# A change to a kernel

A Trainium2 kernel in raw Bass. Each change is traced through the code before it is run; then its result is given, and at the end why.

## The inputs

From the reference program:

~~~python
D_MODEL = 1024
BATCH = 1
SEQ = 1024
DEPTH = 2
GRID_W = 64
CTX_LEN = 256
ROPE_THETA = 10000.0
Q_BLOCK = 128
EPS = 1e-6
HALF_WIDTH = D_MODEL // 2
A_HEAD_DIM = 64
A_HEADS = HALF_WIDTH // A_HEAD_DIM
A_KV_HEADS = 2
A_WIDTH = A_HEADS * A_HEAD_DIM
A_KV_WIDTH = A_KV_HEADS * A_HEAD_DIM
B_HEAD_DIM = 128
B_HEADS = HALF_WIDTH // B_HEAD_DIM
B_WIDTH = B_HEADS * B_HEAD_DIM
B_CONV = 3
B_CHUNK = 128
IN_EVEN = A_WIDTH + 2 * A_KV_WIDTH + 4 * B_WIDTH + 4 * B_HEADS
MIX_EVEN = A_WIDTH + B_WIDTH
C_HEAD_DIM = 64
C_V_DIM = 2 * C_HEAD_DIM
C_HEADS = HALF_WIDTH // C_V_DIM
C_WIDTH = C_HEADS * C_V_DIM
D_HEADS = 4
D_Q_LORA = 256
D_KV_LORA = 128
D_NOPE = 64
D_ROPE = 32
D_V_DIM = HALF_WIDTH // D_HEADS
D_WIDTH = D_HEADS * D_V_DIM
IN_ODD = 3 * C_WIDTH + D_Q_LORA + D_KV_LORA + D_ROPE
MIX_ODD = C_WIDTH + D_WIDTH
N_EXPERTS = 32
N_GROUPS = 4
TOP_K = 2
D_EXPERT = 512
MOE_BLOCK = 128
kernel_name = "hybrid_gqa_mlstm_diffattn_mla_moe_prefix_dit"
~~~

The reference program's inputs, by name, type and shape:

~~~text
x: float32 [1, 1024, 1024]
c: float32 [1, 1024]
ctx: float32 [1, 256, 1024]
c_ctx: float32 [1024]
w_ada: float32 [2, 1024, 6144]
b_ada: float32 [2, 6144]
g_mix: float32 [2, 1024]
g_ffn: float32 [2, 1024]
e_w_in: float32 [1, 1024, 2832]
e_w_out: float32 [1, 1024, 1024]
e_g_q: float32 [1, 64]
e_g_k: float32 [1, 64]
e_conv_w: float32 [1, 3, 1024]
e_conv_b: float32 [1, 1024]
e_b_gates: float32 [1, 16]
e_g_h: float32 [1, 512]
o_w_in: float32 [1, 1024, 1952]
o_w_out: float32 [1, 1024, 1024]
o_g_qc: float32 [1, 64]
o_g_kc: float32 [1, 64]
o_lam: float32 [1, 4, 64]
o_g_sub: float32 [1, 128]
o_g_cq: float32 [1, 256]
o_w_uq: float32 [1, 256, 384]
o_g_ckv: float32 [1, 128]
o_w_ukv: float32 [1, 128, 768]
o_g_qd: float32 [1, 96]
o_g_kd: float32 [1, 96]
w_router: float32 [1024, 32]
b_router: float32 [32]
w1: float32 [2, 32, 1024, 512]
w3: float32 [2, 32, 1024, 512]
w2: float32 [2, 32, 512, 1024]
~~~

## The kernel

This version passes the check below. Parts that the changes do not touch are left out, as marked.

~~~python
import math
from contextlib import ExitStack
import numpy as np
import concourse.bass as bass
from concourse import mybir
F32 = mybir.dt.float32
I32 = mybir.dt.int32
U32 = mybir.dt.uint32
F32R = mybir.dt.float32r
ALU = mybir.AluOpType
ACT = mybir.ActivationFunctionType
AX = mybir.AxisListType
P = 128
D = 1024
KD = D // P
SEQ, CTX = 1024, 256
T = SEQ + CTX
NT, NTC = T // P, CTX // P
NTL = NT - NTC
PAIRS = NT // 2
GRID_W = 64
EPS = 1e-6
AH, AD, AKV = 8, 64, 2
BH, BD = 4, 128
AW, AKW, BW = AH * AD, AKV * AD, BH * BD
IN_EVEN = AW + 2 * AKW + 4 * BW + 4 * BH
CH, CD, CV = 4, 64, 128
# ... lines 28 to 32 left out
NE, NG, DE = 32, 4, 512
# ... lines 34 to 37 left out
AHEAD = 4
LISTW = MAXB + 2 * AHEAD
YB = -(-(MAXB + AHEAD - 1) * UNIT // P)
RING = 20
CHUNKS = 6
FIXED = 2
EARLY_SLOTS = 8
# ... lines 45 to 49 left out
class Count:
    def __init__(self, nc, name):
        self.sem, self.base, self.k = nc.alloc_semaphore(name), 0, 0
    def up(self, k=1):
        self.k += k
        return self.sem, k
    def now(self):
        return self.sem, self.base + self.k
    def but(self, n):
        return self.sem, self.base + self.k - n
    def turn(self, i, per):
        if i is None:
            return
        self.start = self.base + self.k if not hasattr(self, "start") or self.start is None else self.start
        self.base, self.k, self.per = self.start + i * per, 0, per
    def turned(self, turns):
        assert self.k == self.per, (self.k, self.per)
        self.base, self.k, self.start = self.start + turns * self.per, 0, None
# ... lines 68 to 93 left out
RSTD_1, RSTD_N = 6, 8
COLS_A = 96
COL_C, COL_CC, COL_GMIX, COL_GFFN, COL_CW, COL_CB = 0, 8, 16, 32, 48, 72
COLS_B = 80
V_SH1, V_SC1, V_G1, V_SH2, V_SC2, V_G2 = range(6)
NCHUNK = 2 * 6 * D // 512
EARLY = 2 * D // 512
LAST = range(NCHUNK - 8, NCHUNK)
# ... lines 102 to 114 left out
def ada_load(eng, A, q, dst, done):
    layer, col = q // (NCHUNK // 2), q % (NCHUNK // 2) * 512
# ... lines 117 to 126 left out
def modulation(nc, g, A, L):
    with nc.cleanup_on_exit():
        last = nc.alloc_sbuf_tensor("wa_last", [P, KD * 512], F32)
        zT, qT = (ap[:, :, :].rearrange("p a t -> p (a t)") for ap in (L.zT, L.qT))
# ... lines 131 to 133 left out
        th = nc.alloc_sbuf_tensor("th", [P, 2 * KD], F32)
# ... lines 135 to 141 left out
        turned, tanh_done, silu_done, picked = (nc.alloc_semaphore(n) for n in ("turned", "tanh_done", "silu_done", "picked"))
        x_sq = nc.alloc_semaphore("mod_x_sq")
        mod_mm, row_out, mod_turned = (nc.alloc_semaphore("mod_" + n) for n in ("mm", "row_out", "turned"))
        c = Count(nc, "dve_step")
        with nc.Block() as block:
# ... lines 147 to 160 left out
            def _(pe):
# ... lines 162 to 167 left out
                def turn(q):
                    pe.wait_ge(row_out, q + 1)
                    ada_turn(pe, L, ps_mt, 4 * q, mrow[:, q % 2, :], mod_turned)
# ... lines 171 to 199 left out
            def _(dve):
                dve.memset(L.cs[:, :, :], 0.0).then_inc(*c.up())
                dve.wait_ge(turned, 1)
# ... lines 203 to 205 left out
                dve.wait_ge(*c.now())
                dve.tensor_tensor(L.pick[:, :], L.pick[:, :], g.ident[:, 64:66], ALU.add).then_inc(*c.up())
                dve.wait_ge(*c.now())
                dve.tensor_tensor(L.pick[:, :], L.pick[:, :], g.ident[:, 96:98], ALU.add).then_inc(picked, 1)
                taps = lambda ap, a: ap.rearrange("p (w k) -> p w k", k=8)[:, :, a:a + 4]
                for a, scale in ((0, 0.5 * BD ** -0.5), (4, 0.5)):
                    dve.tensor_scalar(taps(L.halfw[:, :], a), taps(g.cols[:, COL_CW:COL_CW + 32], a), scale, None, ALU.mult).then_inc(*c.up())
                dve.wait_ge(tanh_done, 1)
                dve.scalar_tensor_tensor(out=th[:, :], in0=th[:, :], scalar=1.0, in1=g.cols[:, 0:2 * KD], op0=ALU.add, op1=ALU.mult).then_inc(*c.up())
                dve.wait_ge(*c.now())
                dve.tensor_scalar(L.cs[:, :, 0:2], th[:, :].rearrange("p (a k) -> p k a", a=2), 0.5, None, ALU.mult).then_inc(silu_done, 1)
                for h in range(2):
# ... lines 218 to 220 left out
                    dve.wait_ge(*c.now())
                    dve.tensor_scalar(L.x[:, h, :], L.x[:, h, :], L.xs[:, h, 2:3], None, ALU.mult).then_inc(*c.up())
                dve.wait_ge(mod_turned, EARLY)
                dve.tensor_tensor(g.mod[:, 0:4 * EARLY, :], ps_mt[:, 0:8 * EARLY].rearrange("p (a w) -> p a w", w=2),
                                  L.ba[:, 0:4 * EARLY].unsqueeze(2).to_broadcast([P, 4 * EARLY, 2]), ALU.add).then_inc(*c.up())
                dve.wait_ge(*c.now())
                ada_gain(dve, g, 0, 0).then_inc(*c.up())
def head_norm_rope(dve, c, g, S, n, hd, gain, rope, src, dst):
    x3 = src.rearrange("p (n d) -> p n d", n=n)
    sq3, nrm3 = S.sq[:, 0:n * hd].rearrange("p (n d) -> p n d", n=n), S.nrm[:, 0:n * hd].rearrange("p (n d) -> p n d", n=n)
    dve.wait_ge(*c.now())
    dve.tensor_tensor(sq3, x3, x3, ALU.mult).then_inc(*c.up())
    dve.wait_ge(*c.now())
    dve.tensor_reduce(S.ss[:, 0:n], sq3, AX.X, ALU.add).then_inc(*c.up())
    dve.wait_ge(*c.now())
    dve.tensor_scalar(S.ss[:, 0:n], S.ss[:, 0:n], 1.0 / hd, EPS, ALU.mult, ALU.add).then_inc(*c.up())
    rstd(dve, c, S.r[:, 0:n], S.ss[:, 0:n], S.s1[:, 0:n], S.s2[:, 0:n])
    dve.wait_ge(*c.now())
    dve.tensor_tensor(nrm3, x3, S.r[:, 0:n].unsqueeze(2).to_broadcast([P, n, hd]), ALU.mult).then_inc(*c.up())
    dve.wait_ge(*c.now())
    gained = nrm3 if rope else dst.rearrange("p (n d) -> p n d", n=n)
    dve.tensor_tensor(gained, nrm3, gain, ALU.mult).then_inc(*c.up())
HEAD_NORM_N = 3 + RSTD_N + 2
def rope_pairs(dve, c, S, x3, out3, cos, sin):
    a, b = S.ra[:, 0:x3.shape[1], 0:cos.shape[2]], S.rb[:, 0:x3.shape[1], 0:cos.shape[2]]
    for first, second, op, at in ((cos, sin, ALU.subtract, 0), (sin, cos, ALU.add, 1)):
        dve.wait_ge(*c.now())
        dve.tensor_tensor(a, x3[:, :, 0::2], first, ALU.mult).then_inc(*c.up())
        dve.tensor_tensor(b, x3[:, :, 1::2], second, ALU.mult).then_inc(*c.up())
        dve.wait_ge(*c.now())
        dve.tensor_tensor(out3[:, :, at::2], a, b, op).then_inc(*c.up())
ROPE_N = 6
# ... lines 253 to 264 left out
def place_of(i, h):
    final = isinstance(i, int) and i == PAIRS - 1
    first = isinstance(i, int) and i == 0 and h == 0
    return first, final, final and h == 1, (i, 0) if h else (i - 1, 1), (i + 1, 0) if h else (i, 1)
# ... lines 269 to 275 left out
def even_project(nc, g, A, L):
    QK = AW + AKW
    Z0, V0 = W_Z, W_V
    with nc.cleanup_on_exit():
        w, x = L.w, L.x
        hT = nc.alloc_sbuf_tensor("hT", [P, 2, KD, P], F32)
# ... lines 282 to 291 stand in the diff
        S.s1 = nc.alloc_sbuf_tensor("hn_s1", [P, 16], F32)
        S.s2 = nc.alloc_sbuf_tensor("hn_s2", [P, 16], F32)
        xs = L.xs
        gqk = nc.alloc_sbuf_tensor("gqk", [P, AH + AKV, AD], F32)
        ps_ab = nc.alloc_psum_tensor("ps_ab", [P, 2, 2, 512], F32)
        ps_r = nc.alloc_psum_tensor("ps_r", [P, 4, 512], F32)
        def s(name):
            return nc.alloc_semaphore("ep_" + name)
# ... lines 300 to 303 left out
        z_done, z_act, z_dve = s("z_done"), s("z_act"), s("z_dve")
# ... lines 305 to 307 left out
        slabs = L.zT[:, :, T - 512:T]
        acc, acc_pool = (L.qT[:, n, T - 512:T] for n in range(2))
        product = [L.qT[:, 2, T - 512:T], L.qT[:, 3, T - 512:T], L.kT[:, T - 512:T],
                   L.v[:, NT - 512 // AKW:NT, :].rearrange("p t n -> p (t n)")]
        slab_in = [s("slab_in0"), s("slab_in1")]
        used_dve = [s("used_dve0"), s("used_dve1")]
# ... lines 314 to 319 stand in the diff
            def _(sp):
                def x_load(n):
                    sp.wait_ge(t_done, 2 * n + 2)
                    sp.dma_start(x[:, n % 2, :], A["x"][0, n * P:(n + 1) * P, :]).then_inc(x_in[n % 2], 16)
                def slab_load(n, half):
# ... lines 325 to 329 left out
                    layer, col = (EARLY + n) // (NCHUNK // 2), (EARLY + n) % (NCHUNK // 2) * 512
                    sp.dma_start(slabs[:, 4 * half:4 * half + 4, :],
                                 A["w_ada"][layer, half * 512:(half + 1) * 512, col:col + 512].rearrange("(k p) n -> p k n", p=P)).then_inc(slab_in[half], 16)
# ... lines 333 to 353 left out
            def _(pool):
# ... lines 355 to 365 left out
                for part in range(4):
                    pool.dma_start(rows[:, :, part * 256:(part + 1) * 256],
                                   zeros[:, :].unsqueeze(1).to_broadcast([P, YB, 256])).then_inc(filled, 16)
                pool.wait_ge(filled, 64)
            @block.tensor
            def _(pe):
# ... lines 372 to 405 left out
                def turn_qk(i, h):
# ... lines 407 to 409 left out
                    to = h
                    if place_of(i, h)[2]:
                        to = 0
                        pe.wait_ge(qt_act, i * 2 + h)
                        pe.wait_ge(qt_dve, i * 2 + h)
                    else:
                        pe.wait_ge(z_act, i * 4 + 2 * h + 2)
                        pe.wait_ge(z_dve, i * 2 + h + 1)
                    for j in range(4):
                        pe.transpose(ps_ab[:, to, 0, j * P:(j + 1) * P], qkr[:, j * P:(j + 1) * P], g.ident)
                    pe.transpose(ps_ab[:, to, 1, 0:P], qkr[:, AW:AW + P], g.ident).then_inc(qt_done, 1)
                def tile(i, h):
                    first, final, last, before, after = place_of(i, h)
                    rows(i, h, (0, 1))
                    if not first:
                        turn_qk(*before)
                    rows(i, h, (2,))
                    if not last:
                        transposes(*after)
                    rows(i, h, (3,))
                    if last:
                        channels(i, h, (0,))
                        turn_qk(i, h)
                        channels(i, h, (1,))
                    else:
                        channels(i, h)
# ... lines 436 to 438 left out
            def _(act):
                act.sem_inc(r_act, 3)
                def squares(i, h):
                    act.wait_ge(x_in[h], i * 16 + 16)
                    if not isinstance(i, int) or i > 0:
                        act.wait_ge(z_dve, i * 2 + h - 1)
# ... lines 445 to 453 left out
                def rows_out(i, h):
                    act.wait_ge(r_done, i * 8 + 4 * h + 1)
                    act.wait_ge(qk_ready, i * 2 + h + 1)
                    act.copy(qk[:, 0:AW].rearrange("p (h k d) -> p k h d", k=AKV, d=AD),
                             ps_r[:, 0, :].rearrange("p (k h d) -> p k h d", k=AKV, d=AD)).then_inc(r_act, 1)
# ... lines 459 to 462 left out
                def gate_out(i, h):
                    act.wait_ge(r_done, i * 8 + 4 * h + 4)
                    act.activation(vo[:, BW:2 * BW], ps_r[:, 3, :], ACT.Tanh, scale=0.5).then_inc(r_act, 1)
                    act.wait_ge(r_act, i * 6 + 3 * h + 6)
                    act.dma_start(g.vo_dram[bass.ds(i * 256 + h * P, P), :], vo[:, :]).then_inc(vo_out, 16)
                def channels_out(i, h, halves=(0, 1)):
                    if is_tile(i, h, FREED):
                        for half in range(2):
                            act.wait_ge(used_dve[half], SUMMED)
                    for half in halves:
                        act.wait_ge(z_done, i * 4 + 2 * h + half + 1)
                        for cc in range(4 * half, 4 * half + 4):
                            m = act.activation(L.zT[:, cc, bass.ds(i * 256 + h * P, P)], ps_ab[:, h, half, (cc % 4) * P:(cc % 4) * P + P], ACT.Identity,
                                               scale=L.halfw[:, cc + 8:cc + 9], bias=L.halfw[:, cc + 24:cc + 25])
                        m.then_inc(z_act, 1)
                def q_out(i, h):
                    if is_tile(i, h, FREED):
                        act.wait_ge(dve_st, 16 * SUMMED)
                        act.wait_ge(pool_st, 16 * SUMMED)
# ... lines 482 to 487 stand in the diff
                        if half:
                            act.wait_ge(product_added, n * 7 + max(k - 4, 1))
                        elif not (isinstance(n, int) and n == 0):
                            act.wait_ge(product_added, n * 7 - 3 + k)
                        act.activation(product[k % 4], slabs[:, k, :], ACT.Copy, scale=L.cs[:, k, 1:2]).then_inc(product_made, 1)
                act.sem_inc(vo_out, 16)
                act.sem_inc(qk_ready, 1)
                def tile(i, h):
                    first, final, last, before, after = place_of(i, h)
                    sums, n = has_sums(i, h), i * 4 + 2 * h
                    if sums and not first:
                        weighed(n, 0)
                    rows_out(i, h)
                    if not first:
                        q_out(*before)
                    if sums and not first:
                        weighed(n, 1)
                    v_out(i, h)
                    if not last:
                        modulate(*after)
                    gate_out(i, h)
                    if sums:
                        for half in range(2):
                            weighed(n if first else n + 1, half)
                    if last:
                        channels_out(i, h, (0,))
                        q_out(i, h)
                        channels_out(i, h, (1,))
                    else:
                        channels_out(i, h)
                    if first:
                        for half in range(2):
# ... lines 520 to 533 stand in the diff
            @block.vector
            def _(dve):
                dve.sem_inc(r_dve, 1)
                def normalise(i, h):
# ... lines 538 to 540 left out
                    dve.wait_ge(*c.now())
# ... lines 542 to 548 left out
                def rows_out(i, h):
                    dve.wait_ge(r_done, i * 8 + 4 * h + 2)
                    if is_tile(i, h, FREED):
                        dve.wait_ge(product_added, 7 * SUMMED)
                    dve.tensor_copy(qk[:, AW:QK], ps_r[:, 1, 0:AKW]).then_inc(*c.up())
                    dve.tensor_copy(L.v[:, bass.ds(i * 2 + h, 1), :], ps_r[:, 1, AKW:2 * AKW].unsqueeze(1)).then_inc(*c.up())
# ... lines 555 to 560 stand in the diff
                    n3 = S.nrm[:, :].rearrange("p (n d) -> p n d", d=AD)
                    o3 = qkr[:, :].rearrange("p (n d) -> p n d", d=AD)
                    cos = g.rope[:, bass.ds(i * 2 + h, 1), 0:32].to_broadcast([P, AH + AKV, 32])
                    sin = g.rope[:, bass.ds(i * 2 + h, 1), 32:64].to_broadcast([P, AH + AKV, 32])
                    rope_pairs(dve, c, S, n3, o3, cos, sin)
                    dve.wait_ge(*c.now())
                    dve.sem_inc(qk_ready, 1)
                def channels_out(i, h, halves=(0, 1)):
                    at = i * 256 + h * P
                    for half in halves:
                        dve.wait_ge(z_act, i * 4 + 2 * h + half + 1)
                        edge = ps_ab[:, h, half, :].rearrange("p (a n) -> p a n", n=P)
                        for end, col in enumerate((0, P - 1)):
                            dve.tensor_copy(L.edges[:, end, 4 * half:4 * half + 4, bass.ds(i * 2 + h, 1)], edge[:, :, col:col + 1])
                        for cc in range(4 * half, 4 * half + 4):
                            z, raw = L.zT[:, cc, bass.ds(at + 1, P - 1)], ps_ab[:, h, half, (cc % 4) * P:(cc % 4) * P + P - 1]
                            m = dve.scalar_tensor_tensor(out=z, in0=raw, scalar=L.halfw[:, cc:cc + 1], in1=z, op0=ALU.mult, op1=ALU.add)
                        m.then_inc(*c.up())
                        dve.wait_ge(*c.now())
                        for cc in range(4 * half, 4 * half + 4):
                            z, raw = L.zT[:, cc, bass.ds(at, P - 1)], ps_ab[:, h, half, (cc % 4) * P + 1:(cc % 4) * P + P]
# ... lines 582 to 587 stand in the diff
                        if half == 0 and not (isinstance(n, int) and n == 0):
                            dve.wait_ge(dve_st, n * 16)
                        for k in range(4 * half, 4 * half + 4):
# ... lines 591 to 593 left out
                            else:
                                dve.wait_ge(*c.now())
                                m = dve.scalar_tensor_tensor(out=acc, in0=slabs[:, k, :], scalar=by, in1=acc, op0=ALU.mult, op1=ALU.add)
                            m.then_inc(*c.up())
                        dve.wait_ge(*c.now())
                        dve.sem_inc(used_dve[half], 1)
                def k_out(i, h):
                    dve.wait_ge(qt_done, i * 2 + h + 2)
                    dve.tensor_copy(L.kT[:, bass.ds(i * 256 + h * P, P)], ps_ab[:, 0 if place_of(i, h)[2] else h, 1, 0:P]).then_inc(qt_dve, 1)
# ... lines 603 to 610 stand in the diff
                    norm_rope(i, h)
                    if not last:
                        modulate(*after)
                    if sums:
                        summed(n if first else n + 1)
                    if last:
                        channels_out(i, h, (0,))
                        k_out(i, h)
                        channels_out(i, h, (1,))
                    else:
# ... lines 621 to 626 stand in the diff
                modulate(0, 0)
# ... lines 628 to 642 stand in the diff
    NC = 64
    def s(name):
        return nc.alloc_semaphore("ml_" + name)
    with nc.cleanup_on_exit():
# ... lines 647 to 649 left out
        cur = nc.alloc_sbuf_tensor("ml_cur", [P, 4, 4, BH], F32)
        m_row = nc.alloc_sbuf_tensor("ml_m_row", [1, 4, P], F32)
        m_col = nc.alloc_sbuf_tensor("ml_m_col", [P, 4], F32)
        halfw, edges = L.halfw, L.edges
        sel = nc.alloc_sbuf_tensor("ml_sel", [P, 2, 32], F32)
        arena = nc.alloc_sbuf_tensor("ml_arena", [P, 4 * T], F32)
        spare = nc.alloc_sbuf_tensor("ml_spare", [P, 4 * 2 * BH * P], F32)
        bc = [room[:, 2 * n * BH * P:2 * (n + 1) * BH * P].rearrange("p (n f) -> p n f", n=2) for room in (spare, arena) for n in range(2)]
        row_dram = nc.dram_tensor("ml_rows", (2, 2, NC, P), F32, kind="Internal").ap()
        staging = nc.alloc_sbuf_tensor("ml_staging", [P, 4, 4, BH, P], F32)
        qs, ks, qa, tm = (staging[:, :, n, :, :] for n in range(4))
        units = [(4 * n, 4 * n + 4) for n in range(SUMMED // 4)]
# ... lines 662 to 668 stand in the diff
        wa.append(arena[:, 0:KD * 512].rearrange("p (k n) -> p k n", n=512))
        assert LATE == len(wa)
        wt = nc.alloc_sbuf_tensor("ml_wt", [P, 2, BH, P], F32)
        mrow = wt[:, :, :, :].rearrange("p d h t -> p d (h t)")
        C = nc.alloc_sbuf_tensor("ml_C", [P, 2, BH, P + 4], F32)
        dn = nc.alloc_sbuf_tensor("ml_dn", [P, 3, BH], F32)
# ... lines 675 to 679 left out
        joined, t_out, z_out, sel_in, blank = s("joined"), s("t_out"), s("z_out"), s("sel_in"), s("blank")
# ... lines 681 to 696 left out
        def turns(eng, body):
# ... lines 698 to 705 left out
        with nc.Block() as block:
            @block.sync
            def _(sp):
# ... lines 709 to 714 left out
                def rows_in(b, step):
                    d, row = b % 2, step * 4 + 4 * (b // 2)
                    for n in range(2):
                        src = row_dram[n, d:d + 1, bass.ds(row, BH), :].rearrange("d r t -> d (r t)")
                        sp.dma_start(bc[b][:, n, :], src.to_broadcast([P, BH * P])).then_inc(loaded[b], 16)
# ... lines 720 to 738 left out
                turns(sp, body)
            @block.gpsimd
            def _(pool):
# ... lines 742 to 746 left out
                    pool.memset(sel[:, kind, kind:kind + 1], 1.0).then_inc(sel_in, 1)
                pool.memset(C[:, :, :, :], 0.0).then_inc(cleared, 1)
# ... lines 749 to 755 stand in the diff
                        for d in range(2):
                            b, tile = 2 * par + d, tiles(par)[d]
# ... lines 758 to 763 left out
                            pool.tensor_copy(cur[:, b, :, :], cols4[:, :, bass.ds(step * 4 + 4 * par + d * NC, BH)]).then_inc(staged, 1)
                            q = L.zT[:, 0:4, bass.ds(tile * P, P)]
                            pool.tensor_copy(qs[:, b, :, :], q).then_inc(staged, 1)
                            pool.tensor_copy(ks[:, b, :, :], L.zT[:, 4:8, bass.ds(tile * P, P)]).then_inc(staged, 1)
                            pool.tensor_tensor(tm[:, b, :, :], g.consts[:, (4 + d) * P:(5 + d) * P].unsqueeze(1).to_broadcast([P, BH, P]),
# ... lines 769 to 772 left out
            def _(pe):
# ... lines 774 to 782 left out
                def turn(n):
                    pe.wait_ge(ada_row, n + 1)
                    each = g.ident.rearrange("p (j w) -> p j w", w=32)[:, :, 0:2]
                    for m in range(4):
                        at = 32 * n + m * 8
                        mm = pe.matmul(ps_n[:, 0, at:at + 8], mrow[:, n % 2, m * P:(m + 1) * P], each, start=True, stop=True)
                    mm.then_inc(ada_turned, 1)
# ... lines 790 to 809 left out
                pe.matmul(ps_s[:, 1, 0:P], g.ident[:, 0:1].to_broadcast([P, P]), ai_col, start=True, stop=True).then_inc(gp, 1)
# ... lines 811 to 825 left out
                def body(it, step, tiles):
                    for b in range(4):
# ... lines 828 to 843 left out
                        for h in range(BH):
# ... lines 845 to 851 left out
            def _(act):
                act.sem_inc(w_ready, 4)
                act.sem_inc(kg_ready, 2)
                def ada_out(n):
                    act.wait_ge(ada_mm, n + 1)
                    if n >= 2:
# ... lines 858 to 866 stand in the diff
                act.activation(g_col, a_col, ACT.Ln, bias=g.ones[:, 0:1]).then_inc(gate_ln, 1)
                act.wait_ge(joined, 1)
                gate(0)
                gate(1)
                ada_out(0)
                act.wait_ge(gd, 6)
                act.activation(ai_row, mx_row, ACT.Exp, scale=-1.0, bias=m_col[:, 1:2]).then_inc(ga, 1)
                act.activation(g_row, a_row, ACT.Exp, bias=m_col[:, 2:3]).then_inc(ga, 1)
# ... lines 875 to 884 stand in the diff
                    for b in range(4):
                        d, u = b % 2, it * 4 + b
                        act.wait_ge(staged, u * 5 + 25)
                        act.wait_ge(sw_ready, u + 1)
                        for h in range(BH):
# ... lines 890 to 893 left out
                        for h in range(BH):
                            w = act.activation(kg[:, d, h, :], ps_k[:, 0, h * P:(h + 1) * P], ACT.Copy, scale=cur[:, b, 1, h:h + 1])
                        w.then_inc(kg_ready, 1)
                turns(act, body)
            @block.vector
            def _(dve):
                def own():
# ... lines 901 to 907 stand in the diff
                for dst, at in ((ig, 0), (dec, 4)):
                    v = [dst[:, d * NC:d * NC + 40].rearrange("p (s h) -> p s h", h=BH) for d in range(2)]
                    dve.tensor_copy(v[0], L.gates[:, :, at:at + 4]).then_inc(*c.up())
                    dve.tensor_copy(v[1][:, 0:2, :], L.gates[:, 1::-1, at + 8:at + 12]).then_inc(*c.up())
                    dve.tensor_copy(v[1][:, 2:10, :], L.gates[:, 9:1:-1, at + 8:at + 12]).then_inc(*c.up())
# ... lines 913 to 925 stand in the diff
                dve.scalar_tensor_tensor(out=lf, in0=dec, scalar=0.0, in1=g_col, op0=ALU.min, op1=ALU.subtract).then_inc(lf_ready, 1)
                dve.wait_ge(gp, 1)
# ... lines 928 to 937 left out
                last, top, m, tmp = (m_row[0:1, n, :].rearrange("o (d r) -> o d r", d=2) for n in range(4))
                for st in range(9):
                    a, b = slice(st * 4, st * 4 + 4), slice(st * 4 + 4, st * 4 + 8)
# ... lines 941 to 943 left out
                    dve.tensor_tensor(m[:, :, b], tmp[:, :, a], last[:, :, a], ALU.add).then_inc(*c.up())
# ... lines 945 to 956 left out
                gated(0)
# ... lines 958 to 962 left out
                gated(1)
                dve.wait_ge(gp, 7)
                dve.tensor_copy(dec[:, 0:NC], ps_s[:, 0, 0:NC]).then_inc(*c.up())
                dve.tensor_copy(dec[:, NC:P], ps_s[:, 1, NC:P]).then_inc(*c.up())
# ... lines 967 to 974 stand in the diff
                dve.sem_inc(c_out, 4)
                dve.wait_ge(ada_turned, LATE)
                for a, b in units:
                    to = slice(4 * (EARLY + a), 4 * (EARLY + b))
                    dve.tensor_tensor(g.mod[:, to, :].rearrange("p (j m) w -> p j m w", m=4), ps_n[:, 0, 8 * a:8 * b].rearrange("p (m j w) -> p j m w", m=4, w=2),
                                      L.ba[:, to].rearrange("p (j m) -> p j m", m=4).unsqueeze(3).to_broadcast([P, b - a, 4, 2]), ALU.add).then_inc(ada_done, 1)
# ... lines 981 to 1024 left out
def even_attend(nc, g, A, L):
    NJ = AH // AKV
# ... lines 1027 to 1059 left out
    def s(name):
        return nc.alloc_semaphore("ea_" + name)
    with nc.cleanup_on_exit():
# ... lines 1063 to 1068 left out
        rb = nc.alloc_sbuf_tensor("ea_rb", [P, 2, NJ * P], F32)
# ... lines 1070 to 1079 left out
        def turned(eng, group):
            who, value = turn_of[group]
            eng.wait_ge(t_act if who == "act" else t_dve, value)
# ... lines 1083 to 1085 left out
        with nc.Block() as block:
            @block.sync
            def _(sp):
# ... lines 1089 to 1091 left out
                for n, (j, k) in enumerate(slabs):
# ... lines 1093 to 1097 left out
                    layer, col = LAST[j] // (NCHUNK // 2), LAST[j] % (NCHUNK // 2) * 512
# ... lines 1099 to 1115 left out
            def _(pe):
# ... lines 1117 to 1126 left out
                def turn(n, i):
                    t, j = pairs[n]
                    group = group_of[n, i]
                    if i == 0:
                        pe.wait_ge(e_done, 2 * n + 2)
                    if group >= BANKS:
                        turned(pe, group - BANKS)
                    for m in range(4):
                        kt, kv = 2 * i + m // 2, m % 2
                        mm = pe.transpose(ps_t[:, group % BANKS, m * P:(m + 1) * P], sx[n % 3][:, kv, kt * P:(kt + 1) * P], g.ident)
                    mm.then_inc(t_done, 1)
# ... lines 1138 to 1276 left out
def mix_out(nc, g, A, layer, M, R):
    tag = f"mo{layer}_"
    HW = 512
    def s(name):
        return nc.alloc_semaphore(tag + name)
# ... lines 1282 to 1284 left out
    for _, kind in tiles:
# ... lines 1286 to 1289 left out
    with nc.cleanup_on_exit():
# ... lines 1291 to 1299 left out
        ss, rs, s1, s2 = (nc.alloc_sbuf_tensor(tag + n, [P, nh], F32) for n in ("ss", "rs", "s1", "s2"))
# ... lines 1301 to 1326 left out
        with nc.Block() as block:
# ... lines 1328 to 1361 left out
            def _(pool):
                def own():
                    pool.wait_ge(*pc.now())
                for n, (tile, kind) in enumerate(tiles):
# ... lines 1366 to 1371 left out
                    last = pool.tensor_tensor(r3, r3, M.gain, ALU.mult)
                    if M.gate is not None:
# ... lines 1374 to 1377 left out
                        last = pool.tensor_tensor(r, r, M.gate[:, n, :], ALU.mult)
# ... lines 1379 to 1521 left out
            def _(dve):
# ... lines 1523 to 1568 left out
                if M.late:
                    dve.wait_ge(ada_added, len(M.late) // 4)
                    scale, gain = 48 + V_SC2 * KD, COL_GFFN + KD
# ... lines 1572 to 1583 left out
    M.gate = L.qT[:, :, :].rearrange("p a t -> p (a t)").rearrange("p (n d) -> p n d", d=BW)
    M.gate_rows = g.vo_dram[:, BW:2 * BW].rearrange("(t p) n -> p t n", p=P)
    M.room = L.zT[:, 4:8, :].rearrange("p a t -> p (a t)")
    M.turned = lambda t, k: L.catT[:, k, t * P:(t + 1) * P]
# ... lines 1588 to 1601 left out
def odd_front(nc, g, A, L, R):
# ... lines 1603 to 1608 left out
    def s(name):
        return nc.alloc_semaphore("of_" + name)
    with nc.cleanup_on_exit():
# ... lines 1612 to 1618 left out
        ra = nc.alloc_sbuf_tensor("of_ra", [P, 2 * CH * 2, CD // 2], F32)
        rb = nc.alloc_sbuf_tensor("of_rb", [P, 2 * CH * 2, CD // 2], F32)
        zl = nc.alloc_sbuf_tensor("of_zl", [P, LZ + DR], F32)
        zj = g.bc["e_g_h"][:, 0:LZ]
        zT = nc.alloc_sbuf_tensor("of_zT", [P, 3, P], F32)
        qk2 = nc.alloc_sbuf_tensor("of_qk2", [P, 2 * DH, DK], F32)
        qkr2 = nc.alloc_sbuf_tensor("of_qkr2", [P, 2 * DH, P], F32)
# ... lines 1626 to 1644 left out
        with nc.Block() as block:
# ... lines 1646 to 1741 left out
                def up(n):
                    pe.wait_ge(zt_out, n + 1)
                    pe.wait_ge(out["l"], n + 1)
                    pe.wait_ge(out["k"], n + 1)
                    if n:
                        pe.wait_ge(lt_out, n)
                    else:
                        pe.wait_ge(up_in, 16)
                        pe.wait_ge(w_in["uq"], 16)
                    if lat(n):
                        for k in range(2):
                            pe.matmul(ps_r[:, bank["l"], 0:QW], zT[:, k, :], wuq[:, k, :], start=k == 0, stop=k == 1)
                    for half, ps in enumerate((ps_r[:, bank["k"], 0:KV], ps_x[:, 0, 0:KV])):
                        mm = pe.matmul(ps, zT[:, 2, :], wukv[:, half * KV:(half + 1) * KV], start=True, stop=True)
                    mm.then_inc(u_done, 1)
# ... lines 1757 to 1774 left out
            def _(act):
# ... lines 1776 to 1783 left out
                def modulate(n):
# ... lines 1785 to 1788 left out
                    for k in range(KD if n else KD // 2):
                        m = act.activation(hT[:, n % 2, k, :], ps_a[:, k // 4, (k % 4) * P:(k % 4 + 1) * P], ACT.Identity,
                                           scale=g.gain[:, 1, 0, k:k + 1, kind], bias=g.mod[:, 48 + V_SH1 * KD + k:48 + V_SH1 * KD + k + 1, kind])
# ... lines 1792 to 1887 left out
            def _(dve):
# ... lines 1889 to 1945 left out
                def heads_out(n):
# ... lines 1947 to 1953 left out
                    to = x3 if lat(n) else r3
# ... lines 1955 to 1961 left out
                def latent_heads_out(n):
# ... lines 1963 to 1967 left out
                    for gain, at in (("o_g_qd", 0), ("o_g_kd", DH)):
                        if at >= part.start:
                            gn = L.gain[gain].unsqueeze(1).to_broadcast([P, DH, DK])
                            dve.tensor_tensor(qkr2[:, at:at + DH, 0:DN], qk2[:, at:at + DH, 0:DN], gn[:, :, 0:DN], ALU.mult).then_inc(*c.up())
                            to = qk2 if lat(n) else qkr2
# ... lines 1973 to 2005 left out
def odd_attend(nc, g, A, L):
# ... lines 2007 to 2009 left out
    CHUNKS = [(a, min(a + 512, T)) for a in range(0, T, 512)]
    GROUPS = [range(a, min(a + 4, NT)) for a in range(0, NT, 4)]
    NC, NG_ = len(CHUNKS), len(GROUPS)
# ... lines 2013 to 2020 left out
    def s(name):
        return nc.alloc_semaphore("oa_" + name)
    with nc.cleanup_on_exit():
# ... lines 2024 to 2032 left out
        t_done, t_out, o_done, o_out = s("t_done"), s("t_out"), s("o_done"), s("o_out")
        vc_in, vd_in = s("vc_in"), s("vd_in")
        with nc.Block() as block:
# ... lines 2036 to 2042 left out
            def _(pe):
# ... lines 2044 to 2055 left out
                def turn(J, gi):
                    n, m = jobs[J]
                    group = NG_ * J + gi
                    if gi == 0:
                        if units[n][1] == "diff":
                            pe.wait_ge(mixed, mixes[n])
                        else:
                            pe.wait_ge(e_done, 2 * n + m + 1)
                    if group > 1:
                        pe.wait_ge(t_out, group - 1)
                    for at, kt in enumerate(GROUPS[gi]):
                        mm = pe.transpose(ps_t[:, group % 2, at * P:(at + 1) * P], sx[:, n % 3, m, kt * P:(kt + 1) * P], g.ident)
                    mm.then_inc(t_done, 1)
# ... lines 2069 to 2086 left out
                for n in range(N):
                    turns = [(J, gi) for J in jobs_in(n) for gi in range(NG_)]
# ... lines 2089 to 2101 left out
            def _(act):
# ... lines 2103 to 2114 left out
                for n in range(N):
                    turns = [(J, gi) for J in jobs_in(n) for gi in range(NG_)]
# ... lines 2117 to 2182 left out
    M.gate = None
    M.room = L.room[:, :]
    M.turned = None
# ... lines 2186 to 2188 left out
def route(nc, g, A, layer, R, nt, early, block):
# ... lines 2190 to 2193 left out
    def s(name):
        return nc.alloc_semaphore(tag + name)
# ... lines 2196 to 2205 left out
    spread, spread2, col = sb("spread", P), sb("spread2", P), sb("col", 16)
    rounds, first = sb("rounds", NE), sb("first", NE)
# ... lines 2208 to 2296 left out
        for part, last in ((slice(0, fixed), lead[:, :]), (slice(fixed, NE), number[:, fixed:NE]))[0 if fixed else 1:]:
# ... lines 2298 to 2382 left out
def experts(nc, g, A, layer, M, R, block):
    tag = f"ex{layer}_"
    def s(name):
        return nc.alloc_semaphore(tag + name)
# ... lines 2387 to 2390 left out
    th, hr, hT = R.work[:, 1536:1664], R.work[:, 1664:1792], R.work[:, 1792:1920]
# ... lines 2392 to 2408 left out
    def _(sp):
        for u in range(3, NE):
            e = expert_of(sp, R, u)
            for c in range(CHUNKS):
# ... lines 2413 to 2416 left out
                of, chunk = (q - RING) // CHUNKS, (q - RING) % CHUNKS
                if chunk == 0 or (of, chunk) == (0, 0):
                    start, more = span_of(sp, of)
                    last = start + more
# ... lines 2421 to 2473 left out
        def up(u, gb):
            pe.wait_ge(x_turned, gb + 2)
            pe.wait_ge(h_ready, gb + 1)
            for c in range(0, 4, 2):
                take(u, c)
                take(u, c + 1)
                at = (u * CHUNKS + c) % RING
                w = R.pair(at).rearrange("p a h n -> p a (h n)")
                for kk in range(4):
                    for n in range(QU):
                        rows, k = slice(n * UNIT, (n + 1) * UNIT), 2 * c + kk
                        mm = pe.matmul(ps_h[rows, :], xT[:, k * UNIT:(k + 1) * UNIT], w[:, :, kk * DE + n * P:kk * DE + (n + 1) * P], start=k == 0, stop=k == KD - 1)
                        if kk % 2 == 0 and n == 0:
                            mm.then_inc(w_used, 1)
            mm.then_inc(up_done, 1)
# ... lines 2489 to 2519 left out
    def _(act):
# ... lines 2521 to 2523 left out
        def gate(gb):
            act.wait_ge(up_done, gb + 1)
            act.wait_ge(th_used, gb + 1)
            act.activation(th, ps_h[:, 0:P], ACT.Tanh, scale=0.5).then_inc(th_done, 1)
# ... lines 2528 to 2538 left out
        for now in range(1, AHEAD):
            gate(now)
            store(now, now - 1, 0)
        with act.Fori(1, inside(total // AHEAD, 2, MAXB // AHEAD) + 1) as i:
            for j in range(AHEAD):
                now = i * AHEAD + j
# ... lines 2545 to 2577 left out
def combine(nc, g, A, M, R, block):
    def s(name):
        return nc.alloc_semaphore("cb_" + name)
# ... lines 2581 to 2586 left out
    row_mm, row_out, gated, summed, y_scaled, y_added = (s(n) for n in ("row_mm", "row_out", "gated", "summed", "y_scaled", "y_added"))
# ... lines 2588 to 2648 left out
def ffn(nc, g, A, layer, M, R, nt, upto):
    with nc.cleanup_on_exit():
        with nc.cleanup_on_exit():
            R.list = nc.alloc_sbuf_tensor(f"list{layer}", [P, LISTW], I32)
            R.table = nc.alloc_sbuf_tensor(f"table{layer}", [P, NE + 1], I32)
            R.perm = nc.alloc_sbuf_tensor(f"perm{layer}", [P, NE], I32)
            R.ring = nc.alloc_sbuf_tensor(f"w_ring{layer}", [P, RING - EARLY_SLOTS, 2, 1024], F32)
            ring = [R.ring[:, q, :, :] for q in range(RING - EARLY_SLOTS)]
            R.slots = R.early + ring if layer else ring + R.early
            R.work = nc.alloc_sbuf_tensor(f"work{layer}", [P, WORK], F32)
            held, room, other = (EARLY_SLOTS, R.early_room, R.ring) if layer else (RING - EARLY_SLOTS, R.ring, R.early_room)
# ... lines 2660 to 2672 left out
def build(nc, A, out, upto=99, only=None):
# ... lines 2674 to 2679 left out
    g.mod = nc.alloc_sbuf_tensor("mod", [P, 96, 2], F32)
    g.gain = nc.alloc_sbuf_tensor("gain", [P, 2, 2, KD, 2], F32)
# ... lines 2682 to 2695 left out
    R.gate = nc.alloc_sbuf_tensor("gate", [P, NT, 2], F32)
# ... lines 2697 to 2699 left out
        L = Shared()
        L.qT = nc.alloc_sbuf_tensor("qT", [P, 4, T], F32)
        L.kT = nc.alloc_sbuf_tensor("kT", [P, T], F32)
        L.v = nc.alloc_sbuf_tensor("v", [P, NT, AKW], F32)
        L.gates = nc.alloc_sbuf_tensor("gates", [P, NT, 4 * BH], F32)
        L.zT = nc.alloc_sbuf_tensor("zT", [P, 8, T], F32)
        L.cs, L.ba, L.pick = g.cs, g.ba, g.pick
        L.halfw = nc.alloc_sbuf_tensor("halfw", [P, 32], F32)
        L.edges = nc.alloc_sbuf_tensor("edges", [P, 2, 8, NT], F32)
# ... lines 2709 to 2719 left out
        L.hb = nc.alloc_sbuf_tensor("hb", [P, NT, BW], F32)
# ... lines 2721 to 2724 left out
        L.catT = L.zT[:, 0:4, :]
# ... lines 2726 to 2744 left out
        L = Shared()
        L.place = early[:, :, :, :].rearrange("p a h n -> p (a h n)")
        L.go = nc.alloc_sbuf_tensor("go", [P, GO_N], F32)
        L.gain = {n: L.go[:, GO[n][0]:GO[n][0] + GO[n][1]] for n in GO}
        L.neg_lam = nc.alloc_sbuf_tensor("neg_lam", [P, 1], F32)
        cat = nc.alloc_sbuf_tensor("cat1", [P, NTL * D], F32)
        L.cat = cat[:, :].rearrange("p (t d) -> p t d", d=D)
        L.scratch = cat[:, :]
# ... lines 2753 to 2768 left out
        L.room = nc.alloc_sbuf_tensor("room", [P, 4 * D], F32)
# ... lines 2770 to 2773 left out
    R.final = lambda t: out[0, t * P:(t + 1) * P, :]
# ... lines 2775 to 2792 left out
    turned = list(range(FIXED)) + [r for r in spread if r >= FIXED]
# ... lines 2794 to 2824 left out
~~~

## The check

Each version is built for the chip and then run in the instruction-level simulator with its race detector on. The run must end, and the outputs must be finite and agree with the reference within bounds. A version can fail by a data race, a semaphore race, a deadlock, NaN or inf, wrong values, a read of memory that it has not written, or a refusal by the build. The simulator fills memory that was never written with NaN and refuses most reads of bytes that still belong to an earlier tile. The race detector takes semaphore waits and drains, with what follows from them, as order. Queue order serves between TensorE's matmuls and transposes, except in the row-tile case below; on another engine it does not order a compute instruction's write after an earlier compute instruction's read, whatever the distance. It also counts as data races, when nothing orders them, two engines on one PSUM bank and 32-partition quadrant, reads included; two matmuls from different row tiles of one tiling mode into one bank and quadrant; and two Pool instructions in which different Q7 cores both read or both write the same 16 partitions, the cores being counted from each operand's start partition. A wait on an engine's compute instruction covers its earlier compute instructions. Most reads of SBUF or PSUM bytes last written under another tensor's name are refused, padding included.

## Change 1, to the kernel above

~~~diff
--- before.py
+++ after.py
@@ -282,10 +282,11 @@
         S = Shared()
         qk = nc.alloc_sbuf_tensor("qk", [P, QK], F32)
         S.sq = nc.alloc_sbuf_tensor("sq", [P, QK], F32)
-        S.nrm = nc.alloc_sbuf_tensor("nrm", [P, QK], F32)
+        turning = nc.alloc_sbuf_tensor("turning", [P, 2 * QK], F32)
+        S.nrm = turning[:, 0:QK]
         qkr = S.sq
-        S.ra = nc.alloc_sbuf_tensor("ra", [P, AH + AKV, AD // 2], F32)
-        S.rb = nc.alloc_sbuf_tensor("rb", [P, AH + AKV, AD // 2], F32)
+        S.ra, S.rb = (turning[:, QK + n * QK // 2:QK + (n + 1) * QK // 2].rearrange("p (n d) -> p n d", d=AD // 2) for n in range(2))
+        th = turning[:, 0:8 * P].rearrange("p (a n) -> p a n", n=P)
         vo = nc.alloc_sbuf_tensor("vo", [P, 2 * BW], F32)
         S.ss = nc.alloc_sbuf_tensor("hn_ss", [P, 16], F32)
         S.r = nc.alloc_sbuf_tensor("hn_r", [P, 16], F32)
@@ -314,6 +315,7 @@
         product_made, product_added = s("product_made"), s("product_added")
         dve_st, pool_st = s("dve_st"), s("pool_st")
         FREED = SUMMED // 2
+        settled, squashed, gated = s("settled"), s("squashed"), s("gated")
         c = Count(nc, "ep_dve_step")
         with nc.Block() as block:
             @block.sync
@@ -482,6 +484,12 @@
                     act.wait_ge(qt_done, i * 2 + h + 2)
                     act.copy(L.qT[:, :, bass.ds(i * 256 + h * P, P)],
                              ps_ab[:, 0 if place_of(i, h)[2] else h, 0, :].rearrange("p (a n) -> p a n", n=P)).then_inc(qt_act, 1)
+                def squash(t):
+                    act.wait_ge(z_dve, t + 2)
+                    act.wait_ge(settled, 2 * (t + 1 if t + 1 < NTC else t))
+                    for a, b, scale in ((0, 4, BD ** 0.5), (4, 8, 1.0)):
+                        m = act.activation(th[:, a:b, :], L.zT[:, a:b, t * P:(t + 1) * P], ACT.Tanh, scale=scale)
+                    m.then_inc(squashed, 1)
                 def weighed(n, half):
                     act.wait_ge(slab_in[half], n * 16 + 16)
                     for k in range(4 * half, 4 * half + 4):
@@ -520,14 +528,11 @@
                             weighed(1, half)
                     if not final:
                         squares(i + 1, h)
+                    if not first and not last:
+                        squash(i * 2 + h - 1)
                 act.sem_inc(x_sq, 2)
                 modulate(0, 0)
-                tile(0, 0)
-                tile(0, 1)
-                with act.Fori(0, FREED // 2 - 1) as j:
-                    tile(j + 1, 0)
-                    tile(j + 1, 1)
-                for i in range(FREED // 2, PAIRS):
+                for i in range(PAIRS):
                     tile(i, 0)
                     tile(i, 1)
                 act.wait_ge(vo_out, 16 * NT + 16)
@@ -555,6 +560,8 @@
                     dve.tensor_tensor(L.gates[:, bass.ds(i * 2 + h, 1), :], ps_r[:, 1, 2 * AKW:2 * AKW + 4 * BH].unsqueeze(1),
                                       g.bc["e_b_gates"].unsqueeze(1), ALU.add).then_inc(r_dve, 1)
                 def norm_rope(i, h):
+                    if i > 0:
+                        dve.wait_ge(gated, i * 2 + h - 1)
                     dve.wait_ge(r_act, i * 6 + 3 * h + 4)
                     dve.wait_ge(qt_done, i * 2 + h + 1)
                     head_norm_rope(dve, c, g, S, AH + AKV, AD, gqk[:, :, :], True, qk[:, :], None)
@@ -582,6 +589,19 @@
                             m = dve.scalar_tensor_tensor(out=z, in0=raw, scalar=L.halfw[:, cc + 16:cc + 17], in1=z, op0=ALU.mult, op1=ALU.add)
                     if halves[-1]:
                         m.then_inc(z_dve, 1)
+                def settle(t):
+                    dve.wait_ge(z_dve, t + 1)
+                    sides = ((0, L.edges[:, 0, :, t:t + 1], L.zT[:, :, t * P - 1:t * P]), (1, L.edges[:, 1, :, t - 1:t], L.zT[:, :, t * P:t * P + 1]))
+                    for end, edge, _ in sides:
+                        tap = (16, 0)[end]
+                        dve.tensor_tensor(edge, edge, L.halfw[:, tap:tap + 8].unsqueeze(2), ALU.mult).then_inc(*c.up())
+                    dve.wait_ge(*c.now())
+                    for _, edge, z in sides:
+                        dve.tensor_tensor(z, z, edge, ALU.add).then_inc(settled, 1)
+                def gate(t):
+                    dve.wait_ge(squashed, t + 1)
+                    z = L.zT[:, :, t * P:(t + 1) * P]
+                    dve.scalar_tensor_tensor(out=z, in0=th, scalar=1.0, in1=z, op0=ALU.add, op1=ALU.mult).then_inc(gated, 1)
                 def summed(n):
                     for half in range(2):
                         dve.wait_ge(slab_in[half], n * 16 + 16)
@@ -603,8 +623,11 @@
                 def tile(i, h):
                     first, final, last, before, after = place_of(i, h)
                     sums, n = has_sums(i, h), i * 4 + 2 * h
+                    t = i * 2 + h
                     if sums and not first:
                         summed(n)
+                    if t > 1:
+                        gate(t - 2)
                     rows_out(i, h)
                     if not first:
                         k_out(*before)
@@ -621,6 +644,8 @@
                         channels_out(i, h)
                     if first:
                         summed(1)
+                    if t not in (0, NTC, NT - 1):
+                        settle(t)
                     if not final:
                         normalise(i + 1, h)
                 dve.sem_inc(xh_ready, 2)
@@ -628,15 +653,7 @@
                 dve.wait_ge(L.rest_in, 16 * (1 + len(g.broadcasts)))
                 dve.tensor_copy(gqk[:, 0:AH, :], g.bc["e_g_q"].unsqueeze(1).to_broadcast([P, AH, AD])).then_inc(*c.up())
                 dve.tensor_copy(gqk[:, AH:, :], g.bc["e_g_k"].unsqueeze(1).to_broadcast([P, AKV, AD])).then_inc(*c.up())
-                tile(0, 0)
-                tile(0, 1)
-                turns = FREED // 2 - 1
-                with dve.Fori(0, turns) as j:
-                    c.turn(j, 2 * (1 + RSTD_1) + 2 * (2 + HEAD_NORM_N + ROPE_N) + 2 * (2 * KD + 2))
-                    tile(j + 1, 0)
-                    tile(j + 1, 1)
-                c.turned(turns)
-                for i in range(turns + 1, PAIRS):
+                for i in range(PAIRS):
                     tile(i, 0)
                     tile(i, 1)
 def even_mlstm(nc, g, A, L):
@@ -662,7 +679,7 @@
         LATE = len(units)
         VV, HW = 4 * BH * (P + 4), 2 * BH * P
         third = nc.alloc_sbuf_tensor("ml_third", [P, VV + 2 * HW], F32)
-        tb = [third[:, VV:VV + T], spare[:, 2 * 2 * BH * P:2 * 2 * BH * P + T]]
+        tb = [room.rearrange("p (a n) -> p a n", n=2 * P) for room in (third[:, VV:VV + 8 * P], spare[:, 2 * 2 * BH * P:2 * 2 * BH * P + 8 * P])]
         vv = third[:, 0:VV].rearrange("p (b h e) -> p b h e", b=4, h=BH)
         sw, kg = (third[:, VV + n * HW:VV + (n + 1) * HW].rearrange("p (d h t) -> p d h t", d=2, h=BH) for n in range(2))
         wa = [staging[:, 2 * n:2 * n + 2, :, :, :].rearrange("p a b h t -> p (a b h t)").rearrange("p (k n) -> p k n", n=512) for n in range(2)]
@@ -749,7 +766,7 @@
                 pool.memset(L.hb[:, :, :], 0.0).then_inc(cleared, 1)
                 pool.wait_ge(cleared, 2)
                 pool.sem_inc(staged, 20)
-                pool.wait_ge(z_out, 8)
+                pool.wait_ge(z_out, 2)
                 pool.wait_ge(tabs_ready, 1)
                 def body(it, step, tiles):
                     for par in range(2):
@@ -858,9 +875,7 @@
                         act.wait_ge(ada_turned, n - 1)
                     act.copy(mrow[:, n % 2, :], ps_c[:, n % 2, :]).then_inc(ada_row, 1)
                 def gate(cc):
-                    if cc > 1:
-                        act.wait_ge(z_out, cc - 1)
-                    act.activation(tb[cc % 2], L.zT[:, cc, :], ACT.Tanh, scale=BD ** 0.5 if cc < 4 else 1.0).then_inc(t_out, 1)
+                    act.activation(tb[cc], L.zT[:, 4 * cc:4 * cc + 4, T - 2 * P:T], ACT.Tanh, scale=(BD ** 0.5, 1.0)[cc]).then_inc(t_out, 1)
                 act.wait_ge(gate_abs, 1)
                 act.activation(a_col, bcum, ACT.Exp, scale=-1.0).then_inc(gate_exp, 1)
                 act.wait_ge(gate_exp, 1)
@@ -875,10 +890,7 @@
                 ada_out(1)
                 act.wait_ge(gd, 7)
                 act.activation(em_col, em_col, ACT.Exp, scale=-1.0).then_inc(ga, 1)
-                gate(2)
                 ada_out(2)
-                for cc in range(3, 8):
-                    gate(cc)
                 act.wait_ge(tabs_ready, 1)
                 act.wait_ge(ada_turned, LATE)
                 def body(it, step, tiles):
@@ -901,7 +913,8 @@
                     dve.wait_ge(*c.now())
                 def gated(cc):
                     dve.wait_ge(t_out, cc + 1)
-                    dve.scalar_tensor_tensor(out=L.zT[:, cc, :], in0=tb[cc % 2], scalar=1.0, in1=L.zT[:, cc, :], op0=ALU.add, op1=ALU.mult).then_inc(z_out, 1)
+                    z = L.zT[:, 4 * cc:4 * cc + 4, T - 2 * P:T]
+                    dve.scalar_tensor_tensor(out=z, in0=tb[cc], scalar=1.0, in1=z, op0=ALU.add, op1=ALU.mult).then_inc(z_out, 1)
                 for dst in (ig, dec):
                     dve.memset(dst, 0.0).then_inc(*c.up())
                 own()
@@ -913,13 +926,13 @@
                 own()
                 dve.wait_ge(blank, 2)
                 dve.scalar_tensor_tensor(out=bcum, in0=dec, scalar=-1.0, in1=dec, op0=ALU.mult, op1=ALU.max).then_inc(gate_abs, 1)
-                for end, tap in ((0, 16), (1, 0)):
-                    dve.tensor_tensor(edges[:, end, :, :], edges[:, end, :, :], halfw[:, tap:tap + 8].unsqueeze(2).to_broadcast([P, 8, NT]), ALU.mult).then_inc(*c.up())
+                t = NT - 1
+                sides = ((16, edges[:, 0, :, t:t + 1], L.zT[:, :, t * P - 1:t * P]), (0, edges[:, 1, :, t - 1:t], L.zT[:, :, t * P:t * P + 1]))
+                for tap, edge, _ in sides:
+                    dve.tensor_tensor(edge, edge, halfw[:, tap:tap + 8].unsqueeze(2), ALU.mult).then_inc(*c.up())
                 own()
-                z4 = L.zT[:, :, :].rearrange("p a (t n) -> p a t n", n=P)
-                for a, b in ((0, NTC), (NTC, NT)):
-                    for end, to, of, col in ((0, slice(a, b - 1), slice(a + 1, b), P - 1), (1, slice(a + 1, b), slice(a, b - 1), 0)):
-                        dve.tensor_tensor(z4[:, :, to, col], z4[:, :, to, col], edges[:, end, :, of], ALU.add).then_inc(*c.up())
+                for _, edge, z in sides:
+                    dve.tensor_tensor(z, z, edge, ALU.add).then_inc(*c.up())
                 own()
                 dve.sem_inc(joined, 1)
                 dve.wait_ge(gate_ln, 1)
@@ -967,8 +980,6 @@
                 own()
                 dve.wait_ge(ga, 3)
                 dve.sem_inc(tabs_ready, 1)
-                for cc in range(2, 8):
-                    gated(cc)
                 dve.sem_inc(sw_ready, 2)
                 dve.sem_inc(n_done, 2)
                 dve.sem_inc(h_out, 2)
~~~

### Trace

1. Hunks in order.
- Buffers: `nrm`, `ra`, `rb` merge into `turning` [P, 1280]; `th` overlays columns 0:1024.
- Semaphores `settled`, `squashed`, `gated` are added.
- ACT gets `squash(t)`, and the Fori in the ACT tile loop is unrolled.
- DVE `norm_rope` waits on `gated`.
- DVE gets `settle(t)` and `gate(t)`, called in `tile`; its Fori and `c.turn` go.
- mLSTM: `tb` becomes two [P,4,256] views; Pool waits `z_out` 2.
- mLSTM ACT `gate` runs twice, on the last two tiles; the DVE `gated` does likewise.
- The edge join shrinks to t=9.
- `gated(2..7)` go.

2. Space and shapes. QK = 512+128 = 640. `S.nrm` is 0:640, `ra` 640:960 and `rb` 960:1280, each [P,10,32]. The old total was 640+320+320 = 1280 floats, so nothing grows. `S.nrm` is now an AP, and `S.nrm[:, 0:n * hd]` slices it legally. `th` overlaps nrm, ra and 64 columns of rb, so its lifetime must be separated from the rope scratch.

3. Squash counts. Write t' = 2i+h. ACT calls `squash(t'-1)` for t' = 1..8, that is t = 0..7. `settle` runs at t' = 1,3,4,5,6,7,8, giving `settled` 2,4,...,14. The waits are: squash(0) 2, squash(1) 2 (2 is not below NTC, so t=1), squash(2) 4 from settle(3), squash(3) 6, and squash(7) 14 from settle(8). Each wait covers the settle that writes the right edge of tile t. Tile 1 borders the context end and needs settle(1) only. The increments all come from DVE in order, so no other increment can meet a wait.

4. Is `th` free when ACT writes it? squash(t) waits `z_dve` t+2, incremented by the last instruction of channels_out(t+1). In DVE tile t+1 the order is gate(t-1), rows_out, k_out, norm_rope, modulate, channels_out. So that wait covers both the rope reads of ra/rb/nrm and gate(t-1)'s read of `th`. For t=0 it is z_dve 2, after norm_rope of tile 1. For t=7 it is 9, after tile 8.

5. Can DVE overwrite `th` too early? norm_rope(t') waits `gated` t'-1. Tile 2 wants 1, from gate(0); tile 9 wants 8, from gate(7), both issued earlier in the same tile. The wait sits before `head_norm_rope`, so the write of nrm is ordered after gate's read by completion, not by queue order. Tile 1 has no wait, and squash(0) comes after it.

6. gate(t-2) waits `squashed` t-1: tile 2 wants 1, tile 5 wants 4, tile 9 wants 8. The increment is on the second activation, and a wait covers the earlier one. zT tile t is last touched by settle(t+1), which ACT waited for through `settled`; gate then writes after ACT's reads. Later settles write from tile t+1 upward only.

7. Settle arithmetic. End 0 multiplies `edges[:, 0, :, t]` by tap 16 and adds at column t*P-1; end 1 multiplies `edges[:, 1, :, t-1]` by tap 0 and adds at t*P. The removed join paired the same sides. Is any pair done twice or left out? Pairs (0,1),(2,3),...,(7,8) are done in the projection, (8,9) in mLSTM, and (1,2) was excluded before also. The t=9 multiplications use edges[0,9] and edges[1,8]; neither was scaled by settle(8), which took edges[0,8] and edges[1,7].

8. Order inside settle. `dve.wait_ge(z_dve, t + 1)` follows channels_out(t), and covers the edge copies and both taps. It is met, because z_dve gains one per tile, and `halves[-1]` is 0 for the split (0,) call in the last tile. The multiplications are followed by `wait_ge(*c.now())`. The two adds write different columns. Operands are [P,8,1] throughout, so shapes agree.

9. Slabs occupy zT tiles 6..9. settle(5) writes columns 639 and 640 only, and settle(6) writes column 768 after channels_out(6), where ACT has waited `used_dve`. With 1280-512 = 768 the slab area begins exactly at tile 6. gate(6) and gate(7) run in tiles 8 and 9, after it is freed.

10. Deadlock? ACT at the end of t' needs z_dve t'+1 and settled. DVE needs for these only ACT's channels_out(t') and earlier work, all issued before squash. DVE tile t'+1 then needs squashed t', which ACT has issued without needing that tile. `squares(i + 1, h)` precedes squash and keeps its old wait. Its output buffer is in omitted lines; a D-wide result does not fit the 640-wide nrm.

11. Unrolling. All indices are integers now, and the semaphore formulas are the same functions of i. `c.turn` and `c.turned` disappear together, so the counter runs on plainly. `has_sums` is in omitted lines; its value for integer i = 1, 2 cannot be read. PE and SP loops left out may stay rolled, since only counts couple them.

12. mLSTM. `tb[0]` is third VV:VV+1024, exactly `sw`; `tb[1]` is spare 2048:3072, inside 4096 and past `bc[1]`, which ends at 2048. ACT waits `joined`, which follows own(). gate(0) takes channels 0..3 with BD**0.5, gate(1) 4..7 with 1.0; `gated(0)` and `gated(1)` wait t_out 1 and 2. Together they cover tiles 8 and 9.

13. Does the later DVE use of sw race with gated(0)'s read? The old final gated calls are gone, but the `own()` before `dve.wait_ge(ga, 3)` waits on the later `dec` copies, and a wait covers earlier instructions. ACT's wait removed with cc > 1 protected buffer reuse, which no longer occurs. Pool's `z_out` 2 is reached exactly. Other waits on z_out or t_out, if any, lie in omitted lines.

14. Legality: Tanh with immediate scale reads SBUF and writes SBUF; no new PSUM access appears. Tiles 0..7 are complete before the block ends, and the next block's Pool reads them.

15. Weighing: no printed line gives a fault. The riskiest access is ACT writing `th` over the rope scratch; `act.wait_ge(z_dve, t + 2)` closes it one way and `dve.wait_ge(gated, i * 2 + h - 1)` the other. The remaining doubt is in the omitted helpers. The forecast is a pass.

Verdict before the run: it passes the check (chance of passing: 84 in 100).

### Result

The version passed the check. It also gave the right result on a Trainium2 chip.

## Why change 1 passed

A near version deadlocked:

~~~text
DeadlockException: Deadlock detected!
simulate(): machine quiescent with 15 timeline(s) still parked — deadlock:
  The program has branches, so an instruction said to be still to come may never run.
  Core 0: DVE is stuck at I-3154 (TensorScalarPtr, kernel.py:604): ep_squashed (Sem133) is 7 and must be >= 8. Everything 
~~~

From that version to this one:

~~~diff
--- before.py
+++ after.py
@@ -529,5 +529,5 @@
                     if not final:
                         squares(i + 1, h)
-                    if not first and not final:
+                    if not first and not last:
                         squash(i * 2 + h - 1)
                 act.sem_inc(x_sq, 2)
~~~

The easiest place to break is the count between ACT's `squash` and DVE's `gate`. `NT` is 10. DVE calls `gate(t - 2)` in tiles 2 to 9, so gate(0) to gate(7) run, and the last waits `dve.wait_ge(squashed, t + 1)` for 8. ACT must therefore squash eight times. In `place_of`, `final` is true for both tiles of the last pair (8 and 9), while `last` is true only for tile 9. With `if not first and not last:` ACT squashes in tiles 1 to 8, which gives 8.

The near version had `not final`. It also skipped tile 8, so squash(7) never ran and only seven increments came. Its message says just that: `ep_squashed (Sem133) is 7 and must be >= 8`, with DVE stuck. The instruction is most likely the `scalar_tensor_tensor` in `gate`, in tile 9.

The added squash(7) can itself be met: it waits `z_dve` 9, which DVE's tile 8 gives, and `settled` 14, which settle(8) completes as the seventh settle of two increments each.

The overlay of `th` on the rope scratch is ordered both ways: ACT waits `act.wait_ge(z_dve, t + 2)` before writing it, and DVE waits `dve.wait_ge(gated, i * 2 + h - 1)` before reusing it. The deciding rule, that each wait needs enough increments, comes from the code and the message.

The trace in hindsight. The forecast was right. Steps 3 and 6 decided it: squash in tiles 1 to 8 gives eight increments, and tile 9's gate(7) wants exactly 8. Step 10 found no cycle between ACT and DVE, and steps 4 and 5 closed the overlay of `th`. 

Step 9 took the tile at which the slabs are freed from `is_tile` and `SUMMED`, whose lines are left out. Step 10 could not see the output of `squares`, step 11 could not see `has_sums`, and step 13 left other waits on `z_out` and `t_out` open. The passing run settles these doubts for this version; the right result on the chip agrees.

To carry over. When a per-tile stage runs a tile or two behind on one engine and is consumed on another, count the producer's calls under its first and last guards against the consumer's highest wait, checking whether a guard names the last pair or the last tile.
